# A change to a kernel

A Trainium2 kernel in raw Bass. Each change is traced through the code before it is run; then its result is given, and at the end why.

## The inputs

From the reference program:

~~~python
D_MODEL = 1024
BATCH = 1
SEQ = 512
DEPTH = 1
GDN_HEADS = 8
GDN_DK = 128
GDN_DV = 128
SSD_HEADS = 16
SSD_HEADDIM = 64
SSD_GROUPS = 2
SSD_STATE = 128
CONV_K = 4
CHUNK = 64
D_FF = 2816
FFN_CONV_K = 3
EPS = 1e-6
GDN_QK = GDN_HEADS * GDN_DK
GDN_V = GDN_HEADS * GDN_DV
SSD_D = SSD_HEADS * SSD_HEADDIM
SSD_BC = SSD_GROUPS * SSD_STATE
SSD_HPG = SSD_HEADS // SSD_GROUPS
MIX_WIDTH = GDN_V + SSD_D
GDN_CONV_CH = 2 * GDN_QK + GDN_V
SSD_CONV_CH = SSD_D + 2 * SSD_BC
IN_SPLITS = (GDN_QK, GDN_QK, GDN_V, GDN_V, GDN_HEADS, GDN_HEADS,
             SSD_D, SSD_D, SSD_BC, SSD_BC, SSD_HEADS)
D_IN_PROJ = sum(IN_SPLITS)
DEPTH_2 = 2
Q_BLOCK = 128
NORM_EPS = 1e-6
SB_HEADS = 8
SB_HEAD_DIM = 64
SB_WIDTH = SB_HEADS * SB_HEAD_DIM
POOL_WINDOWS = (2, 4, 8, 16)
POOL_GROUPS = len(POOL_WINDOWS)
POOL_WIDTH = D_MODEL - SB_WIDTH
POOL_GROUP_DIM = POOL_WIDTH // POOL_GROUPS
EVEN_IN_WIDTH = 3 * SB_WIDTH + POOL_WIDTH
EVEN_MIX_WIDTH = SB_WIDTH + POOL_WIDTH
GLA_HEADS = 4
def setup_inputs(seed=0):
    out = dict(first_inputs(seed))
    for name, value in second_inputs(seed + 1).items():
        if name != "x":
            out[name + "_2"] = value
    return out
def setup_inputs(seed=0):
    import zlib
    import numpy as np
    out = dict(_drawn_inputs(seed))
    spreads = {}
    factors = {'ffn_conv_b': 2.775,
     'mix_norm_even_2': 5.283,
     'sb_q_gain_2': 8.0,
     'sb_k_gain_2': 8.0,
     'mix_norm_odd_2': 4.386,
     'gla_b_a_2': 26.933,
     'gla_o_gain_2': 23.639,
     'ffn_norm_2': 4.37,
     'ffn_conv_b_2': 8.0}
    for name, (base, spread) in spreads.items():
        noise = np.random.default_rng([zlib.crc32(name.encode()), seed]).standard_normal(out[name].shape)
        drawn = base * np.exp(spread * noise) if base else spread * noise
        out[name] = __import__('jax').numpy.asarray(drawn.astype(out[name].dtype))
    for name, factor in factors.items():
        out[name] = (out[name] * factor).astype(out[name].dtype)
    return out
~~~

## The kernel

This version passes the check below. Parts that the changes do not touch are left out, as marked.

~~~python
from contextlib import ExitStack
import numpy as np
import concourse.bass as bass
from concourse import mybir
F32 = mybir.dt.float32
F32R = mybir.dt.float32r
ALU = mybir.AluOpType
ACT = mybir.ActivationFunctionType
P = 128
S = 512
D = 1024
KD = D // P
F = 2816
KF = F // P
HALF = KF // 2
TILE = 4 * S
RAW = 4
SPLIT = 2
EPS = 1e-6
def at(base, i, per):
    return base if i is None else base + per * i
class Columns:
    def __init__(self):
        self.start, self.n = {}, 0
    def add(self, name, n):
# ... lines 26 to 36 left out
def program(nc, x_in, w8, w11, par_in, cst_in, small_in, out, plan):
    cols = columns()
    ctx = ExitStack()
    with ctx:
# ... lines 41 to 45 left out
        X = fixed("X", [P, KD * S])
        base_h = top[0]
        HH = fixed("HH", [P, KD * S], F32R)
        HL = fixed("HL", [P, KD * S], F32R)
        Y = nc.alloc_sbuf_tensor_at("Y", [P, KD * S], F32, offset=base_h)
        raw = [fixed(f"raw{j}", [P, HALF * P]) for j in range(RAW)]
        whi = [fixed(f"whi{j}", [P, HALF * P], F32R) for j in range(SPLIT)]
        wlo = [fixed(f"wlo{j}", [P, HALF * P], F32R) for j in range(SPLIT)]
# ... lines 54 to 57 left out
        FREE = top[0]
        TMP = nc.sbuf_usable_end // 32 * 32 - 6 * TILE
        def place(name, n, offset, dt=F32):
            assert offset >= FREE and offset + 4 * n <= nc.sbuf_usable_end, name
            return nc.alloc_sbuf_tensor_at(name, [P, n], dt, offset=offset)
# ... lines 63 to 70 left out
        def tile(t, k):
            return t[:, k * S:(k + 1) * S]
        def dtile(t, k):
            return t[:, bass.ds(k * S, S)]
        sq = [place(f"sq{j}", S, TMP + j * TILE) for j in range(2)]
        hn = [place(f"hn{j}", S, TMP + (2 + j) * TILE) for j in range(2)]
        ln = place("ln", S, TMP + 4 * TILE)
        rs = place("rs", S, TMP + 5 * TILE)
        squares = place("squares", KD * S, FREE + 24 * TILE)
        taps = [place(f"taps{j}", S, TMP + j * TILE) for j in range(4)]
# ... lines 81 to 86 stand in the diff
        sems = {}
        def sem(name):
            if name not in sems:
                sems[name] = ctx.enter_context(nc.semaphore(name))
            return sems[name]
        params_in, small_loaded, x_loaded = sem("params_in"), sem("small_loaded"), [sem(f"x_loaded{j}") for j in range(KD // 2)]
        raw_in = [sem(f"raw_in{j}") for j in range(RAW)]
        w_hi_ready, w_lo_ready = sem("w_hi_ready"), sem("w_lo_ready")
        unit_done = sem("unit_done")
        acc_read = sem("acc_read")
        sq_ready, sq_summed, rms_ready = sem("sq_ready"), sem("sq_summed"), sem("rms_ready")
        sq_added = sem("sq_added")
        hn_ready, hh_ready, h_ready = sem("hn_ready"), sem("hh_ready"), sem("h_ready")
        tap_ready, conv_step = sem("tap_ready"), sem("conv_step")
        silu_ready, prod_ready, fh_ready, f_ready = (sem(n) for n in ("silu_ready", "prod_ready", "fh_ready", "f_ready"))
        scaled = sem("scaled")
        x_ready = sem("x_ready")
# ... lines 104 to 107 left out
        def load_units(sp, src, n0, u0, count):
            kt = src.shape[2] // P
            def group(n0, u0, size, i):
                for j in range(size):
                    u, unit = u0 + j, n0 + j if i is None else i * RAW + (n0 + j)
                    if u >= RAW:
                        sp.wait_ge(w_lo_ready, at(u - RAW + 1, i, RAW))
                    sp.dma_start(raw[u % RAW][:, 0:kt * P],
                                 src[bass.ds(unit, 1), :, :].rearrange("a p c -> p (a c)")
                                 ).then_inc(raw_in[u % RAW], 16)
            head = count % RAW + (RAW if u0 == 0 else 0)
# ... lines 119 to 140 stand in the diff
                    pe.wait_ge(ready[0], ready[1] + k + 1)
                wh, wl = whi[w][:, k * P:(k + 1) * P], wlo[w][:, k * P:(k + 1) * P]
                nc.tensor.matmul(a[:, :], wh, tile(hi, k), start=start and k == 0, stop=False)
                nc.tensor.matmul(a[:, :], wh, tile(lo, k), start=False, stop=False)
                last = nc.tensor.matmul(a[:, :], wl, tile(hi, k), start=False, stop=stop and k == kt - 1)
            if part in (None, 3):
                last.then_inc(unit_done, 1)
        def sums_act(act, c, src, made, n):
            for k in range(n):
                act.wait_ge(*made(k))
                if k >= 2:
                    act.wait_ge(sq_summed, c["ssum"] + k - 1)
                nc.scalar.activation(sq[k % 2][:, :], tile(src, k), ACT.Square).then_inc(sq_ready, 1)
        def rms_act(act, summed, r, width):
            act.wait_ge(sq_summed, summed)
            nc.scalar.activation(ln[:, :], ss[:, :], ACT.Ln, scale=1.0 / width, bias=col("eps")).then_inc(ln_ready, 1)
# ... lines 157 to 172 left out
        def scaled_dve(dve, c, src, gain, used, u0):
            dve.wait_ge(rms_ready, c["rms"] + 1)
            for k in range(KD):
                if k >= 2:
                    dve.wait_ge(used, u0 + k - 1)
                last = nc.vector.scalar_tensor_tensor(out=hn[k % 2][:, :], in0=tile(src, k),
                                                      scalar=col(gain[0], gain[1] + k), in1=rs[:, :],
                                                      op0=ALU.mult, op1=ALU.mult).then_inc(hn_ready, 1)
        POOLED = 4
        def later_act(act, c, gain, made):
            for k in range(KD):
                act.wait_ge(*made(k))
                nc.scalar.activation(tile(HH, k), tile(X, k), ACT.Copy, scale=col(gain[0], gain[1] + k)).then_inc(hh_ready, 1)
                nc.scalar.activation(tile(squares, k), tile(X, k), ACT.Square).then_inc(sq_ready, 1)
            rms_act(act, c["ssum"] + KD - POOLED + 1, c["rms"], D)
        def later_low(dve, c, gain, k):
            dve.wait_ge(hh_ready, c["hh"] + k + 1)
            nc.vector.scalar_tensor_tensor(out=tile(HL, k), in0=tile(X, k), scalar=col(gain[0], gain[1] + k),
                                           in1=tile(HH, k).bitcast(F32), op0=ALU.mult,
                                           op1=ALU.subtract).then_inc(h_ready, 1)
        def later_pool(pool, c):
            for k in range(1, POOLED):
                pool.wait_ge(sq_ready, c["sq"] + k + 1)
# ... lines 196 to 212 stand in the diff
                pool.wait_ge(hh_ready, c["hh"] + k + 1)
                nc.gpsimd.tensor_tensor(tile(HL, k), hn[k % 2][:, :], tile(HH, k).bitcast(F32),
                                        ALU.subtract).then_inc(h_ready, 1)
        def post_act(act, c, later, gain, made):
            rms_act(act, c["ssum"], c["rms"], D)
# ... lines 218 to 240 stand in the diff
            def body(g, i):
                def n(base, per):
                    return at(base + per * g, i, per)
# ... lines 244 to 257 stand in the diff
                        act.wait_ge(prod_ready, n(p0 + j // 2 + 1, 2))
# ... lines 259 to 265 stand in the diff
                def n(base, per):
# ... lines 267 to 284 stand in the diff
                def n(base, per):
                    return at(base + per * g, i, per)
                for b in range(2):
                    pool.wait_ge(silu_ready, n(p0 + b + 1, 2))
                    pool.wait_ge(acc_read, n(t0 + 2 * b + 2, 4))
                    nc.gpsimd.tensor_tensor(taps[2 * b][:, :], taps[2 * b][:, :], taps[2 * b + 1][:, :],
                                            ALU.mult).then_inc(prod_ready, 1)
                    pool.wait_ge(fh_ready, n(p0 + b + 1, 2))
# ... lines 293 to 308 stand in the diff
            def sum_square(k, i=None):
                pe.wait_ge(sq_ready, at(c["sq"] + k + 1, i, 2))
                nc.tensor.matmul(ss[:, :], ones, sq[k % 2][:, :], start=k == 0, stop=k == KD - 1).then_inc(sq_summed, 1)
            def body(g, i):
                for j in range(4):
                    h = j % units
                    multiply(pe, u0 + 4 * g + j, t0 + per * g + j // units, i, 4, per, kt,
                             hi[h] if isinstance(hi, tuple) else hi[:, h * kt * S:(h + 1) * kt * S],
                             lo[h] if isinstance(lo, tuple) else lo[:, h * kt * S:(h + 1) * kt * S],
                             start=h == 0, stop=h == units - 1,
                             ready=(ready[0], ready[1] + h * kt) if g == 0 and j < units else None)
                    if first and g == 0 and j == 0:
                        first()
                    if square and h == 0 and 2 * g + j // 2:
                        sum_square(2 * g + j // 2 - 1, i)
            groups(pe, 2 * units, body)
            if square:
                sum_square(KD - 1)
        def back_act(act, c, kt, units, kt_next, y=None):
            log_exp(act)
# ... lines 329 to 344 stand in the diff
            def body(g, i):
                for j in range(4):
                    if (j + 1) % units == 0:
                        t, k = c["t"] + per * g + j // units, at(per * g + j // units, i, per)
# ... lines 349 to 360 stand in the diff
        def scratch(name, tiles):
            t = place(name, tiles * S, off[0])
            off[0] += tiles * TILE
# ... lines 364 to 368 left out
        gla_decay = place("gla_decay", GH * GC, FREE + 43 * TILE)
# ... lines 370 to 372 left out
        gla_sq = [place(f"gla_sq{j}", S, FREE + j * TILE) for j in range(2)]
        gla_rs = [place(f"gla_rs{j}", S, FREE + (2 + j) * TILE) for j in range(4)]
        K0, V0, Q0, R0 = 1, 1 + GH, 1 + 3 * GH, 1 + 4 * GH
# ... lines 376 to 379 left out
        g_sq, g_sum, g_ln, g_rs, g_on = (sem("gla_" + n) for n in ("sq_ready", "sum_done", "ln_ready", "rs_ready", "o_normed"))
        def gla_act(act, c):
# ... lines 382 to 390 stand in the diff
                act.wait_ge(g_ln, h + 1)
                nc.scalar.activation(gla_rs[h][:, :], gla_rs[h][:, :], ACT.Exp, scale=-0.5).then_inc(g_rs, 1)
            def gates(h):
                act.wait_ge(g_diff, h + 1)
                nc.scalar.activation(gla_exp[h % 2][:, :], gla_exp[h % 2][:, :], ACT.Exp,
                                     scale=1 / 16).then_inc(g_exp, 1)
                nc.scalar.activation(gla_decay[:, h * GC:(h + 1) * GC], gla_cum[:, CH - 1:S:CH], ACT.Exp,
                                     scale=1 / 16).then_inc(g_exp, 1)
            log_exp(act)
            read(0, gla_low[0:16, :], rows=16)
            for h in range(GH):
# ... lines 402 to 405 left out
                nc.scalar.activation(gla_abs[:, :], bank[h % 2][:, :], ACT.Abs, bias=col("gla_b", h)).then_inc(g_abs, 1)
# ... lines 407 to 425 left out
            for j in range(2 * GH):
                if j >= 2:
                    act.wait_ge(g_sum, j - 1)
                nc.scalar.activation(gla_sq[j % 2][:, :], tile(gla_o, j), ACT.Square).then_inc(g_sq, 1)
# ... lines 430 to 433 left out
        def gla_o_act(act, n):
            act.wait_ge(g_odone, n + 1)
            nc.scalar.activation(gla_o[:, :].rearrange("p (j t) -> p j t", t=S)[:, :, n * CH:(n + 1) * CH],
                                 bank[4 + n % 2][:, :].rearrange("p (j t) -> p j t", t=CH), ACT.Copy).then_inc(g_ocopied, 1)
        def split_high(act, c):
            for k in range(KD):
                act.wait_ge(hn_ready, c["hn"] + k + 1)
                nc.scalar.activation(tile(HH, k), hn[k % 2][:, :], ACT.Copy).then_inc(hh_ready, 1)
        def gla_dve(dve, c):
# ... lines 443 to 449 stand in the diff
                nc.vector.tensor_tensor(tile(gla_kf, h), tile(gla_kf, h), gla_exp[h % 2][:, :], ALU.mult).then_inc(g_kdec, 1)
            lo(0)
            dve.wait_ge(g_reset, 2)
            for h in range(GH):
                lo(K0 + h)
                b = bank[h % 2]
                dve.wait_ge(g_abs, h + 1)
                nc.vector.tensor_scalar(gla_min[:, :], b[:, :], col("gla_b", h), 0.0, ALU.add, ALU.min).then_inc(g_step, 1)
                dve.wait_ge(g_soft, 2 * h + 2)
                dve.wait_ge(g_step, 3 * h + 1)
                nc.vector.tensor_tensor(gla_min[:, :], gla_min[:, :], gla_abs[:, :], ALU.subtract).then_inc(g_step, 1)
# ... lines 461 to 498 left out
            for k in range(KD):
# ... lines 500 to 505 left out
                nc.vector.tensor_tensor(hn[k % 2][:, :], tile(gla_o, k), tile(gla_r, k), ALU.mult).then_inc(hn_ready, 1)
# ... lines 507 to 510 left out
        def gla_pool(pool, c):
            pool.wait_ge(acc_read, c["t"] + 1)
# ... lines 513 to 516 left out
        def turn(pe, out, src):
            for k in range(4):
                last = nc.tensor.transpose(out[:, k * P:(k + 1) * P], src[:, k * P:(k + 1) * P], ident)
# ... lines 520 to 527 stand in the diff
                    pe.wait_ge(g_ocopied, n - 1)
                for j in range(2 * GH):
                    last = nc.tensor.matmul(bank[4 + n % 2][:, j * CH:(j + 1) * CH],
# ... lines 531 to 546 stand in the diff
                    pe.wait_ge(g_vcopied, j - 1)
                turn(pe, bank[4 + j % 2], tile(gla_vf, j % 2)).then_inc(g_vturned, 1)
            for j in range(2 * GH):
# ... lines 550 to 555 stand in the diff
                    turn_v(2 * GH - 1)
                pe.wait_ge(g_kdec, h + 1)
                if h >= 2:
                    pe.wait_ge(g_kcopied, h - 1)
                turn(pe, bank[2 + h % 2], tile(gla_kf, h)).then_inc(g_kturned, 1)
            for n in range(GC):
                mult(R0 + n)
                pe.wait_ge(g_kcopied, GH)
                pe.wait_ge(g_vcopied, 2 * GH)
                if n >= 2:
                    pe.wait_ge(g_state, 4 * (n - 1))
                lo = CH * (n % 2)
# ... lines 568 to 582 left out
        MH = place("MH", KD * S, off[0], F32R)
# ... lines 584 to 587 left out
        sb_vf, sb_pooled = sb_w, sb_sp
        b_vturned, b_vcopied, b_win, b_count, b_pooled, b_pool = (sem("sb_" + n) for n in (
            "v_turned", "v_copied", "window_step", "counted", "pooled", "pool_projected"))
        b_sq, b_sum, b_ln, b_rs, b_n = (sem("sb_" + n) for n in ("sq_ready", "sum_done", "ln_ready", "rs_ready", "qk_normed"))
# ... lines 592 to 594 left out
        sb_qgain = place("sb_qgain", 1, TMP - 32)
        sb_rs, sb_ln = scratch("sb_rs", 1), scratch("sb_ln", 1)
        def span(kb):
# ... lines 598 to 608 stand in the diff
            def read_qk(m):
                if m >= 2:
                    act.wait_ge(b_n, m - 1)
                if m == 0:
                    act.wait_ge(b_win, 20)
                read(8 + m, tile(sb_raw, m % 2))
                act.wait_ge(acc_read, t0 + 8 + m + 1)
                if m:
                    act.wait_ge(b_sum, m)
                nc.scalar.activation(sq[0][:, :], tile(sb_raw, m % 2), ACT.Square).then_inc(b_sq, 1)
            def rms_qk(m):
                act.wait_ge(b_sum, m + 1)
                if m:
                    act.wait_ge(b_n, m)
                nc.scalar.activation(sb_ln[:, :], bank[5][:, :], ACT.Ln, scale=1 / HD, bias=col("eps")).then_inc(b_ln, 1)
                act.wait_ge(b_ln, m + 1)
# ... lines 625 to 633 stand in the diff
            read_qk(0)
            rms_qk(0)
            high(0)
# ... lines 637 to 641 left out
            for h in range(2 * NP):
                for kb in (3, 2, 1, 0):
# ... lines 644 to 650 left out
                    nc.scalar.activation(a, a, ACT.Ln, bias=1.0).then_inc(b_soft, 1)
# ... lines 652 to 661 left out
                    high(4 + h // 2 - 1)
            high(7)
        def sb_dve(dve, c):
# ... lines 665 to 671 stand in the diff
                                      bank[j % 2][:, :].rearrange("p (c v) -> p c v", c=4)).then_inc(b_vcopied, 1)
            def to_hn(k, wait, src, scalar):
                dve.wait_ge(*wait)
                if k >= 2:
                    dve.wait_ge(h_ready, c["h"] + k - 1)
                nc.vector.tensor_scalar(hn[k % 2][:, :], src, scalar, None, ALU.mult).then_inc(hn_ready, 1)
            def pooled(g):
# ... lines 679 to 684 left out
                nc.vector.scalar_tensor_tensor(out=tile(sb_pooled, g % 2), in0=win, scalar=1.0 / w, in1=tile(sb_xb, g),
                                               op0=ALU.mult, op1=ALU.subtract).then_inc(b_pooled, 1)
            def normed(m):
                dve.wait_ge(b_rs, m + 1)
                dst = tile((sb_qn, sb_kn)[m % 2], m // 2 % 2)
                if m >= 4:
                    dve.wait_ge(b_arg, 8 * (m // 2 - 1))
# ... lines 692 to 700 stand in the diff
                if j:
                    pooled(j - 1)
                if j >= 2:
                    to_hn(j - 2, (b_pool, j - 1), bank[2 + j % 2][:, :], col("pool_scale", j - 2))
            dve.wait_ge(b_gain, 1)
            lo(8)
# ... lines 707 to 725 left out
        def sb_pool(pool, c):
            step = 0
            for g in range(4):
                src, win = tile(sb_xb, g), tile(sb_win, g % 2)
                pool.wait_ge(acc_read, c["t"] + 4 + g + 1)
                for d in range(g + 1):
# ... lines 732 to 737 left out
                    nc.gpsimd.tensor_tensor(dst[:, sh:S], src[:, sh:S], src[:, 0:S - sh], ALU.add).then_inc(b_win, 1)
                    src, step = dst, step + 2
            for k in range(KD):
                pool.wait_ge(hh_ready, c["hh"] + k + 1)
                nc.gpsimd.tensor_tensor(tile(ML, k), hn[k % 2][:, :], tile(MH, k).bitcast(F32),
# ... lines 743 to 750 stand in the diff
                if g >= 2:
                    pe.wait_ge(hn_ready, c["hn"] + g - 1)
                nc.tensor.matmul(bank[2 + g % 2][:, :], small[:, S + g * P:S + (g + 1) * P], tile(sb_pooled, g % 2),
                                 start=True, stop=True).then_inc(b_pool, 1)
            def sum_qk(m):
# ... lines 756 to 758 left out
                nc.tensor.matmul(bank[5][:, :], halves, sq[0][:, :], start=True, stop=True).then_inc(b_sum, 1)
            def scores(h):
# ... lines 761 to 763 left out
                if h == 0:
                    pe.wait_ge(hn_ready, c["hn"] + 4)
# ... lines 766 to 783 left out
            def values(h):
                r = slice(HD * (h % 2), HD * (h % 2) + HD)
                pe.wait_ge(b_w, 4 * h + 4)
                if h and h % 2 == 0:
                    pe.wait_ge(hn_ready, c["hn"] + 4 + h // 2)
# ... lines 789 to 792 left out
            def turn_v(j):
                pe.wait_ge(acc_read, t0 + j + 1)
# ... lines 795 to 809 stand in the diff
            mult(8)
            project_pool(2)
# ... lines 812 to 882 left out
        def sums_exp_act(act):
# ... lines 884 to 886 left out
            for table, sign in ((t_sum, 1.0), (t_negsum, -1.0)):
                nc.scalar.activation(table[:, :].rearrange("p (c n) -> p c n", c=NC), sums, ACT.Copy,
                                     scale=sign).then_inc(a_steps, 1)
# ... lines 890 to 931 left out
        def slot_act(act, s, j):
            act.wait_ge(unit_done, at(s.u + j + 1, s.i, 4))
            split_hi(act, s.u + j + 2, s.i, 4, KD)
            if j < s.taps:
# ... lines 936 to 938 left out
                nc.scalar.activation(tile(conv_out, j), acc[(s.t + j) % 2][:, :], ACT.Identity, scale=conv_col(s, j, 3),
                                     bias=conv_col(s, j, 4)).then_inc(c_tap, 1)
# ... lines 941 to 965 left out
        def slot_pe(pe, s, j, part=None):
# ... lines 967 to 978 left out
        def gdn_act(act, s, h0, i):
            def n(base, per=1):
                return at(base + per * h0, i, per)
            def rms(k, width, src, out):
# ... lines 983 to 986 left out
            def decays(out, sign, sums, ready, step):
                for k in range(NC):
                    nc.scalar.activation(chunk(out, k), chunk(bank[4], k), ACT.Relu, scale=sign,
                                         bias=head_col(sums, 8 * k, h0, i)).then_inc(s_relu, 1)
# ... lines 991 to 1264 left out
        def rest_act(act, c, k):
# ... lines 1266 to 1268 left out
            if REST[k][1]:
                w = cols.start["ssd_conv"] + 5 * REST[k][1]
                nc.scalar.activation(REST[k][0][:, :], acc[t % 2][:, :], ACT.Identity, scale=par[:, w + 3:w + 4],
                                     bias=par[:, w + 4:w + 5]).then_inc(c_tap, 1)
# ... lines 1273 to 1292 left out
        def rest_pe(pe, c, k, part=None):
            u, t, _ = unit_counts(c, k)
            multiply(pe, u, t, None, 0, 0, KD, HH, HL, part=part)
        def ssd_act(act, c):
# ... lines 1297 to 1308 left out
            def gate(g):
                log_exp(act)
                for k in range(4):
                    act.wait_ge(d_yg, 4 * g + k + 1)
                    if k >= 2:
                        act.wait_ge(d_sum, 4 * g + k - 1)
                    nc.scalar.activation(sd_sq[k % 2][:, :], sd_x[g][k], ACT.Square).then_inc(d_sq, 1)
                act.wait_ge(d_sum, 4 * g + 4)
                nc.scalar.activation(sd_t[:, :], bank[3][:, :], ACT.Ln, scale=1 / 512, bias=col("eps")).then_inc(d_ln, 1)
                act.wait_ge(d_ln, g + 1)
                nc.scalar.activation(sd_t[:, :], sd_t[:, :], ACT.Exp, scale=-0.5).then_inc(d_rs, 1)
# ... lines 1320 to 1526 left out
        def l1_pool(pool, c):
            pool.wait_ge(a_dve, 4)
            decays_pool(pool, 0, None)
            heads(pool, c, lambda eng, s, h0, i: gdn_pool(eng, s, h0, i))
            ssd_pool(pool, c)
        def l1_pe(pe, c):
            multiply(pe, c["u"], c["t"], None, 0, 0, KD, HH, HL, ready=(h_ready, c["h"] - KD))
            gdn_first(c, pe=pe)
# ... lines 1535 to 1546 stand in the diff
                    n[key] += more
            elif kind == "later":
                stages.append((kind, arg, c, made))
                for key, more in LATER:
                    n[key] += more
                n["norm"] = c
            elif kind == "post":
                for key, more in (("rms", 1), ("hn", KD), ("x", KD)):
                    n[key] += more
                made = lambda k, x0=c["x"]: (x_ready, x0 + k + 1)
                later = dict(n)
# ... lines 1558 to 1594 left out
        def _(sp):
# ... lines 1596 to 1622 left out
        def _(act):
# ... lines 1624 to 1649 left out
        def _(dve):
# ... lines 1651 to 1656 left out
            for kind, arg, c, more in stages:
# ... lines 1658 to 1675 left out
                elif kind == "project":
                    back_dve(dve, c, KD, 1, None if more else KD)
                elif kind == "down":
                    back_dve(dve, c, HALF, 2, None if more else KD, Y if arg else None)
        @block.gpsimd
        def _(pool):
            for kind, arg, c, more in stages:
                if kind == "norm":
                    norm_pool(pool, c)
# ... lines 1685 to 1691 stand in the diff
                elif kind == "sb":
                    sb_pool(pool, c)
                elif kind == "gla":
                    gla_pool(pool, c)
                elif kind == "up":
                    up_pool(pool, c)
        @block.tensor
        def _(pe):
            pe.wait_ge(params_in, 32)
            for kind, arg, c, more in stages:
# ... lines 1702 to 1707 left out
                elif kind == "project1":
                    back_pe(pe, c, KD, 2, (HH, OH), (HL, OL), (h_ready, c["h"] - 2 * KD), square=True,
                            first=lambda: ssd_sums(pe, 1))
# ... lines 1711 to 1720 left out
def units(w, kt):
# ... lines 1722 to 1742 left out
def kernel(**a):
# ... lines 1744 to 1765 left out
    taps = np.concatenate([a["gdn_conv_w"], np.zeros((1, 3 * D), np.float32)])
    put("conv", taps.reshape(5, 3, 8, P).transpose(3, 2, 1, 0).reshape(P, -1))
    taps = np.concatenate([a["ssd_conv_w"], a["ssd_conv_b"][None]]).reshape(5, 12, P)
    put("ssd_conv", taps[:, [8, 10, 0, 1, 2, 3, 9, 11, 4, 5, 6, 7]].transpose(2, 1, 0).reshape(P, -1))
    put("rows", np.tile(np.concatenate([a[n] for n in ("gdn_dt_bias", "ssd_dt_bias", "gdn_a_log", "ssd_a_log")]), (P, 1)))
# ... lines 1771 to 1777 left out
    first = [np.concatenate([b_a, a_a, dt_s, np.zeros((D, P - 32), np.float32)], axis=1)]
# ... lines 1779 to 1786 left out
    w8 = [np.concatenate(first, axis=1), a["w_out"], pairs(a["w_up"]), np.concatenate(even, axis=1), even_out,
# ... lines 1788 to 1800 left out
~~~

## The check

Each version is built for the chip and then run in the instruction-level simulator with its race detector on. The run must end, and the outputs must be finite and agree with the reference within bounds. A version can fail by a data race, a semaphore race, a deadlock, NaN or inf, wrong values, a read of memory that it has not written, or a refusal by the build. The simulator fills memory that was never written with NaN and refuses most reads of bytes that still belong to an earlier tile.

## Change 1, to the kernel above

~~~diff
--- before.py
+++ after.py
@@ -81,6 +81,10 @@
         FH = place("FH", KF * S, FREE, F32R)
         FL = place("FL", KF * S, FREE + KF * TILE, F32R)
         assert FREE + 2 * KF * TILE <= TMP
+        first_weights = {}
+        for at0 in (0, 8, 16):
+            first_weights[at0] = [tuple(place(f"first_{n}{at0}_{j}", KD * P, FREE + (at0 + 4 * j + 2 * m) * TILE, F32R)
+                                        for m, n in enumerate(("hi", "lo"))) for j in range(2)]
         acc = [ctx.enter_context(nc.psum_tensor(f"acc{j}", [P, S], F32)) for j in range(2)]
         bank = [ctx.enter_context(nc.psum_tensor(f"bank{j}", [P, S], F32)) for j in range(2, 8)]
         ss = bank[0]
@@ -119,22 +123,51 @@
             group(n0, u0, head, None)
             with sp.Fori(0, (count - head) // RAW) as i:
                 group(n0 + head, u0 + head, RAW, i)
-        def split_hi(act, u, i, per, kt):
-            j = u % SPLIT
+        def split_hi(act, u, i, per, kt, first=None, behind=SPLIT):
+            hi = whi[u % SPLIT] if first is None else first[0]
             act.wait_ge(raw_in[u % RAW], at(16 * (u // RAW + 1), i, 16 * per // RAW))
-            if u >= SPLIT:
-                act.wait_ge(unit_done, at(u - SPLIT + 1, i, per))
-            nc.scalar.activation(whi[j][:, 0:kt * P], raw[u % RAW][:, 0:kt * P], ACT.Copy).then_inc(w_hi_ready, 1)
-        def split_lo(dve, u, i, per, kt):
-            j = u % SPLIT
+            if u >= SPLIT and first is None:
+                act.wait_ge(unit_done, at(u - behind + 1, i, per))
+            nc.scalar.activation(hi[:, 0:kt * P], raw[u % RAW][:, 0:kt * P], ACT.Copy).then_inc(w_hi_ready, 1)
+        def split_lo(dve, u, i, per, kt, first=None, behind=SPLIT):
+            hi, lo = (whi[u % SPLIT], wlo[u % SPLIT]) if first is None else first
             dve.wait_ge(w_hi_ready, at(u + 1, i, per))
-            nc.vector.tensor_tensor(wlo[j][:, 0:kt * P], raw[u % RAW][:, 0:kt * P],
-                                    whi[j][:, 0:kt * P].bitcast(F32), ALU.subtract).then_inc(w_lo_ready, 1)
-        def multiply(pe, u, t, i, per, per_t, kt, hi, lo, start=True, stop=True, ready=None, part=None):
+            nc.vector.tensor_tensor(lo[:, 0:kt * P], raw[u % RAW][:, 0:kt * P],
+                                    hi[:, 0:kt * P].bitcast(F32), ALU.subtract).then_inc(w_lo_ready, 1)
+        def last_splits(split, eng, u, j, kt, nxt):
+            if nxt is None:
+                split(eng, u, None, 0, kt)
+            elif j == 2:
+                for m in range(2):
+                    split(eng, u + m, None, 0, kt, nxt[m])
+                split(eng, u + 2, None, 0, kt, None, 2 * SPLIT)
+            else:
+                split(eng, u + 2, None, 0, kt, None, 2 * SPLIT)
+        def accum(c, j):
+            spare = c["spare"]
+            return spare[j] if j < len(spare) else acc[(c["t"] + j) % 2]
+        def fan(pe, c, hi, lo, ready, after=None):
+            u0, n = c["u"], len(c["spare"])
+            w = [c["first"][j] if j < 2 else (whi[(u0 + j) % SPLIT], wlo[(u0 + j) % SPLIT]) for j in range(n)]
+            pe.wait_ge(w_lo_ready, u0 + n)
+            for k in range(KD):
+                pe.wait_ge(ready[0], ready[1] + k + 1)
+                for j in range(n):
+                    a, (wh, wl) = c["spare"][j], (x[:, k * P:(k + 1) * P] for x in w[j])
+                    nc.tensor.matmul(a[:, :], wh, tile(hi, k), start=k == 0, stop=False)
+                    nc.tensor.matmul(a[:, :], wh, tile(lo, k), start=False, stop=False)
+                    last = nc.tensor.matmul(a[:, :], wl, tile(hi, k), start=False, stop=k == KD - 1)
+                    if k == KD - 1:
+                        last.then_inc(unit_done, 1)
+                if after and k in after:
+                    after[k]()
+        def multiply(pe, u, t, i, per, per_t, kt, hi, lo, start=True, stop=True, ready=None, part=None, free=None):
             w, a = u % SPLIT, acc[t % 2]
             if not part:
                 pe.wait_ge(w_lo_ready, at(u + 1, i, per))
-                if start and t >= 2:
+                if free is not None:
+                    pe.wait_ge(acc_read, free)
+                elif start and t >= 2:
                     pe.wait_ge(acc_read, at(t - 1, i, per_t))
             for k in range(kt) if part is None else range(kt * part // 4, kt * (part + 1) // 4):
                 if ready:
@@ -196,17 +229,19 @@
                 if k > 1:
                     pool.wait_ge(sq_added, c["add"] + k - 1)
                 nc.gpsimd.tensor_tensor(tile(squares, 0), tile(squares, 0), tile(squares, k), ALU.add).then_inc(sq_added, 1)
-        def later_pe(pe, c):
-            for k in range(POOLED, KD):
+        def later_pe(pe, c, k0=POOLED, k1=KD):
+            for k in range(k0, k1):
                 pe.wait_ge(sq_ready, c["sq"] + k + 1)
                 nc.tensor.matmul(ss[:, :], ones, tile(squares, k), start=k == POOLED, stop=False).then_inc(sq_summed, 1)
+            if k1 < KD:
+                return
             pe.wait_ge(sq_added, c["add"] + POOLED - 1)
             nc.tensor.matmul(ss[:, :], ones, tile(squares, 0), start=False, stop=True).then_inc(sq_summed, 1)
         def scale(dve, c, j, i=None, per=0, u=None):
             dve.wait_ge(unit_done, at(c["u"] + j + 1, i, per))
             if j == 0:
                 dve.wait_ge(rms_ready, c["rms"])
-            a = acc[(c["t"] + j) % 2]
+            a = accum(c, j)
             nc.vector.tensor_tensor(a[:, :], a[:, :], rs[:, :], ALU.mult).then_inc(scaled, 1)
         def norm_pool(pool, c):
             for k in range(KD):
@@ -218,23 +253,23 @@
             later_act(act, later, gain, made)
         def post_dve(dve, c, y, gain, later, later_gain):
             dve.wait_ge(rms_ready, c["rms"] + 1)
-            for k in range(KD + 2):
-                if k >= 2 and k < KD:
-                    dve.wait_ge(x_ready, c["x"] + k - 1)
+            for k in range(KD + 1):
                 if k < KD:
+                    if k >= 2:
+                        dve.wait_ge(x_ready, c["x"] + k - 1)
                     nc.vector.scalar_tensor_tensor(out=hn[k % 2][:, :], in0=tile(y, k), scalar=col(gain[0], gain[1] + k),
                                                    in1=rs[:, :], op0=ALU.mult, op1=ALU.mult).then_inc(hn_ready, 1)
-                if k >= 2:
-                    later_low(dve, later, later_gain, k - 2)
-        def post_pool(pool, c):
-            for k in range(KD):
-                pool.wait_ge(hn_ready, c["hn"] + k + 1)
-                nc.gpsimd.tensor_tensor(tile(X, k), tile(X, k), hn[k % 2][:, :], ALU.add).then_inc(x_ready, 1)
-        def groups(eng, count, body):
-            body(0, None)
-            if count > 2:
-                with eng.Fori(0, count - 2) as i:
-                    body(1, i)
+                if k:
+                    later_low(dve, later, later_gain, k - 1)
+                if k < KD:
+                    dve.wait_ge(hn_ready, c["hn"] + k + 1)
+                    nc.vector.tensor_tensor(tile(X, k), tile(X, k), hn[k % 2][:, :], ALU.add).then_inc(x_ready, 1)
+        def groups(eng, count, body, single=1):
+            for g in range(single):
+                body(g, None)
+            if count > single + 1:
+                with eng.Fori(0, count - single - 1) as i:
+                    body(single, i)
             body(count - 1, None)
         def up_act(act, c):
             u0, t0, p0 = c["u"], c["t"], c["pair"]
@@ -244,14 +279,15 @@
                 for j in range(4):
                     u, p = u0 + 4 * g + j, p0 + 2 * g + j // 2
                     act.wait_ge(unit_done, n(u0 + j + 1, 4))
-                    split_hi(act, u + 2, i, 4, HALF if g == KF // 2 - 1 and j >= 2 else KD)
+                    if g or j >= 2:
+                        split_hi(act, u + 2, i, 4, HALF if g == KF // 2 - 1 and j >= 2 else KD)
                     act.wait_ge(scaled, n(c["scaled"] + j + 1, 4))
                     if p >= 2:
                         act.wait_ge(f_ready, n(p0 + j // 2 - 1, 2))
                     k = n((c["ffn"] * 2 * KF + j) * 4, 16)
                     w = (lambda m: col("ffn", k + m)) if i is None else (lambda m: dcol("ffn", k + m))
-                    nc.scalar.activation(taps[j][:, :], acc[(t0 + j) % 2][:, :], ACT.Identity, scale=w(2),
-                                         bias=w(3)).then_inc(tap_ready, 1)
+                    a = accum(c, 4 * g + j)
+                    nc.scalar.activation(taps[j][:, :], a[:, :], ACT.Identity, scale=w(2), bias=w(3)).then_inc(tap_ready, 1)
                     if j % 2:
                         act.wait_ge(acc_read, n(t0 + j, 4))
                         nc.scalar.activation(taps[j - 1][:, :], taps[j - 1][:, :], ACT.Silu).then_inc(silu_ready, 1)
@@ -259,7 +295,7 @@
                         pair = n(j // 2, 2)
                         o = tile(FH, pair) if i is None else dtile(FH, pair)
                         nc.scalar.activation(o, taps[j - 1][:, :], ACT.Copy).then_inc(fh_ready, 1)
-            groups(act, KF // 2, body)
+            groups(act, KF // 2, body, 2)
         def up_dve(dve, c):
             u0, t0 = c["u"], c["t"]
             def body(g, i):
@@ -267,18 +303,20 @@
                     return at(base + per * g, i, per)
                 for j in range(4):
                     scale(dve, c, 4 * g + j, i, 4)
-                    split_lo(dve, u0 + 4 * g + j + 2, i, 4, HALF if g == KF // 2 - 1 and j >= 2 else KD)
+                    if g or j >= 2:
+                        split_lo(dve, u0 + 4 * g + j + 2, i, 4, HALF if g == KF // 2 - 1 and j >= 2 else KD)
+                    a = accum(c, 4 * g + j)
                     k = n((c["ffn"] * 2 * KF + j) * 4, 16)
                     w = (lambda m: col("ffn", k + m)) if i is None else (lambda m: dcol("ffn", k + m))
                     dve.wait_ge(tap_ready, n(c["tap"] + j + 1, 4))
-                    nc.vector.scalar_tensor_tensor(out=taps[j][:, 1:S], in0=acc[(t0 + j) % 2][:, 0:S - 1], scalar=w(1),
+                    nc.vector.scalar_tensor_tensor(out=taps[j][:, 1:S], in0=a[:, 0:S - 1], scalar=w(1),
                                                    in1=taps[j][:, 1:S], op0=ALU.mult,
                                                    op1=ALU.add).then_inc(conv_step, 1)
                     dve.wait_ge(conv_step, n(c["conv"] + j + 1, 4))
-                    nc.vector.scalar_tensor_tensor(out=taps[j][:, 2:S], in0=acc[(t0 + j) % 2][:, 0:S - 2], scalar=w(0),
+                    nc.vector.scalar_tensor_tensor(out=taps[j][:, 2:S], in0=a[:, 0:S - 2], scalar=w(0),
                                                    in1=taps[j][:, 2:S], op0=ALU.mult,
                                                    op1=ALU.add).then_inc(acc_read, 1)
-            groups(dve, KF // 2, body)
+            groups(dve, KF // 2, body, 2)
         def up_pool(pool, c):
             t0, p0 = c["t"], c["pair"]
             def body(g, i):
@@ -293,16 +331,21 @@
                     pair = n(b, 2)
                     o, h = (tile(FL, pair), tile(FH, pair)) if i is None else (dtile(FL, pair), dtile(FH, pair))
                     nc.gpsimd.tensor_tensor(o, taps[2 * b][:, :], h.bitcast(F32), ALU.subtract).then_inc(f_ready, 1)
-            groups(pool, KF // 2, body)
+            groups(pool, KF // 2, body, 2)
         def up_pe(pe, c):
             u0, t0 = c["u"], c["t"]
+            spare = len(c["spare"])
             def body(g, i):
+                if g == 0:
+                    first_units(pe, c)
                 for j in range(4):
-                    multiply(pe, u0 + 4 * g + j, t0 + 4 * g + j, i, 4, 4, KD, HH, HL,
-                             ready=(h_ready, c["h"] - KD) if g == 0 and j == 0 else None)
-                    if g == 0 and j == 0:
-                        later_pe(pe, c["norm"])
-            groups(pe, KF // 2, body)
+                    m = 4 * g + j
+                    if m >= spare:
+                        multiply(pe, u0 + m, t0 + m, i, 4, 4, KD, HH, HL, free=t0 if m < spare + 2 else None)
+            groups(pe, KF // 2, body, 2)
+        def first_units(pe, c):
+            fan(pe, c, HH, HL, (h_ready, c["h"] - KD), {KD - 2: lambda: later_pe(pe, c["norm"], POOLED, KD - 1)})
+            later_pe(pe, c["norm"], KD - 1)
         def back_pe(pe, c, kt, units, hi, lo, ready, square=False, first=None):
             u0, t0 = c["u"], c["t"]
             per = 4 // units
@@ -329,16 +372,16 @@
             def body(g, i):
                 for j in range(4):
                     act.wait_ge(unit_done, at(c["u"] + 4 * g + j + 1, i, 4))
-                    u, last = c["u"] + 4 * g + j + 2, g == 2 * units - 1 and j >= 2
-                    if not (last and kt_next is None):
-                        split_hi(act, u, i, 4, kt_next if last else kt)
                     if y and j % 2:
                         k = 2 * g + j // 2
-                        act.wait_ge(acc_read, at(c["t"] + k + 1, i, 2))
                         if k >= 2:
                             act.wait_ge(sq_summed, at(c["ssum"] + k - 1, i, 2))
-                        nc.scalar.activation(sq[k % 2][:, :], tile(y, k) if i is None else dtile(y, at(k, i, 2)),
-                                             ACT.Square).then_inc(sq_ready, 1)
+                        nc.scalar.activation(sq[k % 2][:, :], acc[(c["t"] + k) % 2][:, :], ACT.Square).then_inc(sq_ready, 1)
+                    u, last = c["u"] + 4 * g + j + 2, g == 2 * units - 1 and j >= 2
+                    if last and kt_next:
+                        last_splits(split_hi, act, u, j, kt_next, c["next_first"])
+                    elif not last:
+                        split_hi(act, u, i, 4, kt)
             groups(act, 2 * units, body)
         def back_dve(dve, c, kt, units, kt_next, dst=None):
             per = 4 // units
@@ -349,12 +392,15 @@
                         x, y = (tile if i is None else dtile)(X, k), dst and (tile if i is None else dtile)(dst, k)
                         dve.wait_ge(unit_done, at(c["u"] + 4 * g + j + 1, i, 4))
                         if dst:
+                            dve.wait_ge(sq_ready, at(c["sq"] + per * g + j // units + 1, i, per))
                             nc.vector.tensor_copy(y, acc[t % 2][:, :]).then_inc(acc_read, 1)
                         else:
                             nc.vector.tensor_tensor(x, x, acc[t % 2][:, :], ALU.add).then_inc(acc_read, 1)
                     u, last = c["u"] + 4 * g + j + 2, g == 2 * units - 1 and j >= 2
-                    if not (last and kt_next is None):
-                        split_lo(dve, u, i, 4, kt_next if last else kt)
+                    if last and kt_next:
+                        last_splits(split_lo, dve, u, j, kt_next, c["next_first"])
+                    elif not last:
+                        split_lo(dve, u, i, 4, kt)
             groups(dve, 2 * units, body)
         GH, GC, CH = 4, 8, 64
         off = [FREE]
@@ -382,9 +428,10 @@
             u0, t0 = c["u"], c["t"]
             def read(j, out, func=ACT.Copy, scale=1.0, rows=P):
                 act.wait_ge(unit_done, u0 + j + 1)
-                split_hi(act, u0 + j + 2, None, 0, KD)
+                if j >= 2:
+                    split_hi(act, u0 + j + 2, None, 0, KD)
                 act.wait_ge(scaled, c["scaled"] + j + 1)
-                nc.scalar.activation(out, acc[(t0 + j) % 2][0:rows, :], func, scale=scale).then_inc(acc_read, 1)
+                nc.scalar.activation(out, accum(c, j)[0:rows, :], func, scale=scale).then_inc(acc_read, 1)
             def head_rms(h):
                 act.wait_ge(g_sum, 2 * h + 2)
                 nc.scalar.activation(gla_rs[h][:, :], bank[h][:, :], ACT.Ln, scale=1 / 256, bias=col("eps")).then_inc(g_ln, 1)
@@ -443,7 +490,8 @@
             u0, t0 = c["u"], c["t"]
             def lo(j):
                 scale(dve, c, j)
-                split_lo(dve, u0 + j + 2, None, 0, KD)
+                if j >= 2:
+                    split_lo(dve, u0 + j + 2, None, 0, KD)
             def kdec(h):
                 dve.wait_ge(g_exp, 2 * h + 1)
                 dve.wait_ge(acc_read, t0 + K0 + h + 1)
@@ -520,8 +568,8 @@
             return last
         def gla_pe(pe, c):
             u0, t0 = c["u"], c["t"]
-            def mult(j, ready=None):
-                multiply(pe, u0 + j, t0 + j, None, 0, 0, KD, HH, HL, ready=ready)
+            def mult(j):
+                multiply(pe, u0 + j, t0 + j, None, 0, 0, KD, HH, HL, free=t0 if j < len(c["spare"]) + 2 else None)
             def o_step(n):
                 pe.wait_ge(g_state, 4 * n + 4)
                 if n >= 2:
@@ -531,16 +579,17 @@
                                             gla_s[:, (n % 2) * 1024 + j * P:(n % 2) * 1024 + (j + 1) * P],
                                             tile(gla_q, j // 2)[:, n * CH:(n + 1) * CH], start=True, stop=True)
                 last.then_inc(g_odone, 1)
-            pe.wait_ge(small_loaded, 16)
-            mult(0, ready=(h_ready, c["h"] - KD))
-            later_pe(pe, c["norm"])
-            for h in range(GH):
-                mult(K0 + h)
+            def gate(h):
                 pe.wait_ge(acc_read, t0 + 1)
                 if h >= 2:
                     pe.wait_ge(g_step, 3 * (h - 2) + 1)
                 nc.tensor.matmul(bank[h % 2][:, :], small[0:16, h * P:(h + 1) * P], gla_low[0:16, :],
                                  start=True, stop=True).then_inc(g_gate, 1)
+            pe.wait_ge(small_loaded, 16)
+            first_units(pe, c)
+            for h in range(1, GH):
+                mult(K0 + h)
+                gate(h - 1)
             def turn_v(j):
                 pe.wait_ge(acc_read, t0 + V0 + j + 1)
                 if j >= 2:
@@ -550,6 +599,8 @@
                 mult(V0 + j)
                 if j:
                     turn_v(j - 1)
+                else:
+                    gate(GH - 1)
             for h in range(GH):
                 mult(Q0 + h)
                 if h == 0:
@@ -598,11 +649,14 @@
             return slice(kb * P, S)
         def sb_act(act, c):
             u0, t0 = c["u"], c["t"]
-            def read(j, out):
+            def read(j, out, turned=0):
                 act.wait_ge(unit_done, u0 + j + 1)
-                split_hi(act, u0 + j + 2, None, 0, KD)
+                if j >= 2:
+                    split_hi(act, u0 + j + 2, None, 0, KD)
+                if turned:
+                    act.wait_ge(b_vturned, turned)
                 act.wait_ge(scaled, c["scaled"] + j + 1)
-                nc.scalar.activation(out, acc[(t0 + j) % 2][:, :], ACT.Copy).then_inc(acc_read, 1)
+                nc.scalar.activation(out, accum(c, j)[:, :], ACT.Copy).then_inc(acc_read, 1)
             def high(k):
                 act.wait_ge(hn_ready, c["hn"] + k + 1)
                 nc.scalar.activation(tile(MH, k), hn[k % 2][:, :], ACT.Copy).then_inc(hh_ready, 1)
@@ -625,9 +679,7 @@
                 nc.scalar.activation(sb_rs[:, :], sb_ln[:, :], ACT.Exp, scale=-0.5).then_inc(b_rs, 1)
             nc.scalar.activation(sb_qgain[:, :], col("sb_gain"), ACT.Copy, scale=HD ** -0.5).then_inc(b_gain, 1)
             for j in range(4):
-                if j >= 2:
-                    act.wait_ge(b_vturned, j - 1)
-                read(j, tile(sb_vf, j % 2))
+                read(j, tile(sb_vf, j % 2), j - 1 if j >= 2 else 0)
             for j in range(4):
                 read(4 + j, tile(sb_xb, j))
             log_exp(act)
@@ -665,7 +717,8 @@
             u0, t0 = c["u"], c["t"]
             def lo(j):
                 scale(dve, c, j)
-                split_lo(dve, u0 + j + 2, None, 0, KD)
+                if j >= 2:
+                    split_lo(dve, u0 + j + 2, None, 0, KD)
             def turned(j):
                 dve.wait_ge(b_vturned, j + 1)
                 nc.vector.tensor_copy(sb_vtok[:, :].rearrange("p (c v) -> p c v", c=4)[:, :, j * P:(j + 1) * P],
@@ -692,9 +745,12 @@
                 gain = sb_qgain[:, 0:1] if m % 2 == 0 else col("sb_gain", 1)
                 nc.vector.scalar_tensor_tensor(out=dst, in0=tile(sb_raw, m % 2), scalar=gain,
                                                in1=sb_rs[:, :], op0=ALU.mult, op1=ALU.mult).then_inc(b_n, 1)
-            for j in range(4):
+            for j in range(3):
                 lo(j)
-                turned(j - 1) if j else None
+            turned(0)
+            lo(3)
+            turned(1)
+            turned(2)
             for j in range(4):
                 lo(4 + j)
                 turned(3) if j == 0 else None
@@ -743,8 +799,8 @@
                                         ALU.subtract).then_inc(h_ready, 1)
         def sb_pe(pe, c):
             u0, t0 = c["u"], c["t"]
-            def mult(j, ready=None):
-                multiply(pe, u0 + j, t0 + j, None, 0, 0, KD, HH, HL, ready=ready)
+            def mult(j):
+                multiply(pe, u0 + j, t0 + j, None, 0, 0, KD, HH, HL, free=t0 if j < len(c["spare"]) + 2 else None)
             pe.wait_ge(small_loaded, 16)
             def project_pool(g):
                 pe.wait_ge(b_pooled, g + 1)
@@ -795,15 +851,15 @@
                 if j >= 2:
                     pe.wait_ge(b_vcopied, j - 1)
                 turn(pe, bank[j % 2], tile(sb_vf, j % 2)).then_inc(b_vturned, 1)
-            for j in range(4):
-                mult(j, ready=(h_ready, c["h"] - KD) if j == 0 else None)
-                if j == 0:
-                    later_pe(pe, c["norm"])
-                if j:
-                    turn_v(j - 1)
+            first_units(pe, c)
+            mult(3)
+            turn_v(0)
             for j in range(4):
                 mult(4 + j)
                 if j == 0:
+                    turn_v(1)
+                    turn_v(2)
+                if j == 1:
                     turn_v(3)
                 if j >= 2:
                     project_pool(j - 2)
@@ -1535,12 +1591,18 @@
             pe.wait_ge(a_steps, 8)
             heads(pe, c, lambda eng, s, h0, i: gdn_pe(eng, s, h0, i))
             ssd_pe(pe, c)
-        n = dict(u=0, t=0, sq=0, rms=0, hn=0, h=0, ffn=0, pair=0, scaled=0, ssum=0, add=0, hh=0, tap=0, conv=0, x=0, w8=0, w11=0)
+        SPARE = {"up": (1, 2, 3), "sb": (2, 3, 4), "gla": (4, 5)}
+        FIRST = {("project1", None): 1, ("down", True): 0, ("project", "MH"): 2, ("down", False): 0, ("project", "HH"): 0}
+        n = dict(next_first=None, u=0, t=0, sq=0, rms=0, hn=0, h=0, ffn=0, pair=0, scaled=0, ssum=0, add=0, hh=0, tap=0, conv=0, x=0, w8=0, w11=0)
         made = lambda k: (x_loaded[k // 2], 16)
         stages = []
         LATER = (("sq", KD), ("ssum", KD - POOLED + 1), ("add", POOLED - 1), ("rms", 1), ("hh", KD), ("h", KD))
         for at_, (kind, arg) in enumerate(plan):
             c = dict(n)
+            if kind in SPARE:
+                many, at0 = (3 if plan[at_ - 1][0] == "post" else 2), 8 * FIRST[plan[at_ - 2]]
+                c["spare"], c["first"] = [bank[b] for b in SPARE[kind][:many]], first_weights[at0]
+                stages[-2][2]["next_first"] = first_weights[at0]
             if kind == "norm":
                 stages.append((kind, arg, c, made))
                 for key, more in (("sq", KD), ("ssum", KD), ("rms", 1), ("hn", KD), ("hh", KD), ("h", KD)):
@@ -1685,7 +1747,6 @@
                 elif kind == "later":
                     later_pool(pool, c)
                 elif kind == "post":
-                    post_pool(pool, c)
                     later_pool(pool, more[1])
                 elif kind == "l1":
                     l1_pool(pool, c)
~~~

### Trace

1. Hunks in order.
 - `first_weights`: three sets of four F32R buffers at tiles 0-7, 8-15 and 16-23 above FREE.
 - `split_hi`/`split_lo`: targets and `behind` become arguments. `last_splits`, `accum`, `fan` and `free` in `multiply` are new; they touch `whi`/`wlo`, spare banks, `unit_done`, `acc_read`.
 - `later_pe`: split into ranges. `scale`: uses `accum`.
 - `post_dve`: takes the X add from the removed `post_pool`; `groups` gets `single`.
 - up engines: two single groups, spare banks, first splits skipped.
 - `back_act`/`back_dve`: Square reads `acc`; the copy waits `sq_ready`.
 - gla and sb: `fan` at the front, `gate` and `turn_v` moved.
 - Plan: `SPARE`, `FIRST`, `next_first`; pool call removed.

2. Size of the first buffers. KD*P = 1024 words is 4096 bytes, two TILEs of 2048. Set 0 has hi at tiles 0-1 and 4-5, lo at 2-3 and 6-7. Set 16 ends at tile 23; `squares` begins at 24, so the squares of a post or later stage leave the weights alone.

3. Does set 0 overwrite FH while down still reads it? Down has units=2, kt=11. Unit h=0 reads FH tiles 0-10, h=1 reads 11-21; FL starts at tile 22. `last_splits` runs in the last group (g=3) at j=2, after `act.wait_ge(unit_done, ... 4 * g + j + 1 ...)`, so the last h=0 unit has finished. The remaining unit reads FH 11-21 and FL 33-43. Tiles 0-7 are dead, and the DVE's lo write follows `w_hi_ready`.

4. Double-buffer distances. Let U be the next stage's first unit. At j=2, U and U+1 go to `first`; U+2 waits `unit_done` >= U+2-4+1 = U-1, meaning unit U-2 is done, the last user of that `whi` slot. At j=3, U+3 waits U, meaning unit U-1. Correct, since U and U+1 skip the slots. Raw loads: U+2 waits `w_lo_ready` U-1 and U+3 waits U; the DVE reached those at the preceding j=0 and j=1. No cycle.
 The next stage resumes at `j >= 2` with unit U+4, which needs `unit_done` U+3, so unit U+2 is finished.

5. `fan`. It waits `w_lo_ready, u0 + n`; units 0 and 1 use `first`, unit 2 uses `whi[u0 % 2]`, where step 4 put U+2. Each unit owns one spare bank, so interleaving groups over k clears no other group's written-bits; the Trainium skill's PSUM page makes the clear per bank and quadrant. `ss` is bank[0], in none of the SPARE lists. `later_pe` starts `ss` at k=4 and closes with `stop=True` after the second call, whose early return skips only the first.
 Could `ss` still be read by the earlier rms? The h_ready values follow hn, which follows rms, so that read is over. Spare banks are free by the same chain of data through the previous mix.

6. Accumulator accounting. sb: spare=3, so j=3,4 wait `acc_read` t0 and j=5 waits t0+4, which covers unit 3. gla: j=2,3 wait t0; j=4 waits t0+3, covering unit 2. up with three spares: m=3,4 wait t0, m=5 waits t0+4; with two: m=2,3, then m=4 waits t0+3. All these m lie in single groups; the loop body starts at g=2, 8 trips, then g=10, eleven groups in all. `accum` there returns `acc` for m>=8 with even step, so parity holds.

7. Are first weights overwritten before both units finish? In up, FH(0) is written after `unit_done` u0+2 in order, that is after units 0 and 1; with set 16, FL(0) at tile 22 follows `fh_ready`. For sb and gla, and for OH/OL, MH and ML during the preceding project, the placement lines are left out, so that overlap cannot be decided here. Nothing printed puts a write such as `read(0, gla_low...)` in tiles 4-7.

8. `post_dve`. k=0: hn[0], wait hn_ready 1, add X0, x_ready 1. k=1: hn[1], `later_low` 0 waits hh_ready for tile 0, which ACT makes from x_ready 1; then add X1. k=2: waits x_ready 1 before rewriting hn[0]. k=8: only `later_low` 7. No cycle. Y occupies HH; HH(k) is written after x_ready k+1, which follows the completed read of Y(k) through the DVE's own hn_ready wait. Same-engine read after write is thus semaphored, as the Trainium skill's VectorE page requires. The pool's waits that went with `post_pool` were its own hn_ready waits; `later_pool` waits on sq_ready.

9. `back_act` and `back_dve` share a bank. The DVE waits `sq_ready` at `c["sq"] + per * g + j // units + 1`; for down g=0, j=1 that is sq+1, g=1 j=1 is sq+3 stepping by 2, last is sq+7 and sq+8. ACT made exactly that Square from the same `acc`, so the two reads never meet, and PE waits `acc_read` before rewriting. ACT's `sq_summed` wait for k needs sum k-2, which PE issues after the h=0 unit of tile k-1, already before its current unit. No cycle. The project1 call to `back_dve` is left out; its square path and sq count are taken with the old ACT square.

10. sb order. PE: fan, mult(3), turn_v(0), mult(4), turn_v(1), turn_v(2), mult(5), turn_v(3). mult(4) needs unit 4's lo: ACT splits it in read(2) before the `b_vturned` 1 wait, DVE in lo(2), before turned(0). turn_v(2) needs acc_read t0+3 (read(2), released by turn_v(0)) and b_vcopied 1. lo(3) needs read(3)'s split, placed before its `b_vturned` 2 wait. mult(5) needs read(3), released by turn_v(1). turn_v(3) needs b_vcopied 2, turned(1). DVE turned(2) then lo(4), then turned(3). It runs through, and `sb_vf` is never rewritten before its transpose.

11. gla order. mult(2), gate(0), mult(3), gate(1), mult(4), gate(2), mult(5), gate(3). mult(4) needs read(2), at h=1 on ACT, so h=0 must finish: gate(0) is already issued. mult(5) needs read(3) and h=1 finished: gate(1) precedes. mult(6) needs read(4), h=2 finished: gate(2) precedes. gate(2) waits g_step 1 from h=0. gate(0)'s use of bank[0] follows acc_read t0+1, hence scaled and rms. turn_v on banks 4,5 waits V0's acc_read.

12. Plan. `stages[-2][2]` is the stage before post/later and owns its dict copy; `FIRST` keys match printed kinds, the plan itself being unseen. sb skips mult(2), which needs three spares; its set is that of ("down", True), consistent with a post before it.

13. Weighing. No printed wait fails. The riskiest new access is the write of `first` over FH during down, closed by the `unit_done` wait at j=2 in `back_act`. The residue is the unseen scratch placement, which would show as a data race. The forecast is a pass.

Verdict before the run: it passes the check (chance of passing: 75 in 100).

### Result

The version passed the check. It also gave the right result on a Trainium2 chip.

## Why change 1 passed

A near version failed with a data race:

~~~text
PsumBankConflict: PSUM bank conflict (core 0): Activation READ(acc1) and the earlier DVE READ(acc1) both use PSUM bank 1, partitions 0-31, and nothing orders them: the earlier instruction is DVE instruction #530 and engine Activation is only synchronized with DVE instructions through #528.
Prior Instruction I-4362 : DVE TensorCopy wait:S[unit_done]>=55 out=[dt.float32@Y1_126_set:[[4096, 128], [1, 512]]] in=[dt.float32@acc1_set:[[512, 128], [1, 512]]]  update:S[acc_read]++1
[cut]
~~~

From that version to this one:

~~~diff
--- before.py
+++ after.py
@@ -124,11 +124,11 @@
             with sp.Fori(0, (count - head) // RAW) as i:
                 group(n0 + head, u0 + head, RAW, i)
-        def split_hi(act, u, i, per, kt, first=None):
+        def split_hi(act, u, i, per, kt, first=None, behind=SPLIT):
             hi = whi[u % SPLIT] if first is None else first[0]
             act.wait_ge(raw_in[u % RAW], at(16 * (u // RAW + 1), i, 16 * per // RAW))
             if u >= SPLIT and first is None:
-                act.wait_ge(unit_done, at(u - SPLIT + 1, i, per))
+                act.wait_ge(unit_done, at(u - behind + 1, i, per))
             nc.scalar.activation(hi[:, 0:kt * P], raw[u % RAW][:, 0:kt * P], ACT.Copy).then_inc(w_hi_ready, 1)
-        def split_lo(dve, u, i, per, kt, first=None):
+        def split_lo(dve, u, i, per, kt, first=None, behind=SPLIT):
             hi, lo = (whi[u % SPLIT], wlo[u % SPLIT]) if first is None else first
             dve.wait_ge(w_hi_ready, at(u + 1, i, per))
@@ -141,7 +141,7 @@
                 for m in range(2):
                     split(eng, u + m, None, 0, kt, nxt[m])
-                split(eng, u + 2, None, 0, kt)
+                split(eng, u + 2, None, 0, kt, None, 2 * SPLIT)
             else:
-                split(eng, u + 2, None, 0, kt)
+                split(eng, u + 2, None, 0, kt, None, 2 * SPLIT)
         def accum(c, j):
             spare = c["spare"]
@@ -393,4 +393,5 @@
                         dve.wait_ge(unit_done, at(c["u"] + 4 * g + j + 1, i, 4))
                         if dst:
+                            dve.wait_ge(sq_ready, at(c["sq"] + per * g + j // units + 1, i, per))
                             nc.vector.tensor_copy(y, acc[t % 2][:, :]).then_inc(acc_read, 1)
                         else:
~~~

The easiest place to break is the end of each tile in a `back_act`/`back_dve` stage that copies to `Y`. The passing kernel's Square first waited on `acc_read` and read its source `y` from SBUF. The change makes it `nc.scalar.activation(sq[k % 2][:, :], acc[(c["t"] + k) % 2][:, :], ACT.Square)`, in the same PSUM bank that DVE's `tensor_copy` reads, and drops that wait.

Both engines are released by the same `unit_done` count, so nothing else separates the two reads. `dve.wait_ge(sq_ready, at(c["sq"] + per * g + j // units + 1, i, per))` makes the copy follow that tile's Square. PE rewrites the bank only after `acc_read`, which the copy raises.

The near version lacks this line. It also lacks `behind`, which answers another fault: without it ACT, still in the last group, would wait for the next stage's first unit U, whose HH ACT has yet to make. The message does not concern that fault. Its message shows a DVE TensorCopy carrying only `wait:S[unit_done]>=55` into `Y1_126_set`, against an Activation read of acc1. The cut text does not print that second instruction, but the Square is the only ACT instruction in `back_act` that reads `acc`. The count 55 points to project1: the 6688 input columns take 53 units of 128, so 55 is the end of project1's first tile, and a down stage comes only after project1's 16 units and the 44 of up.

The rule that two reads of one bank by different engines must be ordered comes from the message. The Trainium skill's PSUM page agrees: ScalarE read with VectorE read on one bank and quadrant raised the collision in 20 of 20 executes. The near version on a chip: not run.

The trace in hindsight. The forecast was right, and step 9 decided it: it recounted the DVE's `sq_ready` values, sq+1, sq+3 stepping by 2, then sq+7 and sq+8, and these match the code.

Step 5 is false as a general claim: "The h_ready values follow hn, which follows rms" holds after a post stage, but in a "later" stage `later_low` waits on `hh_ready`, made straight from X, with no hn between.

Step 13 ranked the write of `first` over FH as riskiest, while the near run broke in the pair of step 9.

Steps 7 and 12 rested on left-out scratch lines and an unseen plan, step 11 partly on left-out ACT lines, and step 9 left the project1 call open. By its unit count the near run broke in that very call, in the same pair of Square and copy that step 9 worked through for down. The pass settles the scratch doubt for the paths this run executed.

To carry over. When a change makes one engine read a PSUM bank directly instead of another engine's SBUF copy of it, check that a semaphore orders the two engines' reads of that bank, since two reads on one bank and quadrant also conflict.
